# A change to a kernel

A Trainium2 kernel in raw Bass. Each change is traced through the code before it is run; then its result is given, and at the end why.

## The inputs

From the reference program:

~~~python
D_MODEL = 1024
BATCH = 1
SEQ = 1024
DEPTH = 1
ATT_HEADS = 4
ATT_QK_DIM = D_MODEL // 16
ATT_V_DIM = 2 * ATT_QK_DIM
ATT_WIDTH = ATT_HEADS * ATT_V_DIM
Q_COLS = ATT_HEADS * 2 * ATT_QK_DIM
Q_BLOCK = 128
LRU_WIDTH = D_MODEL // 4
LRU_BLOCKS = 4
LRU_BLOCK_DIM = LRU_WIDTH // LRU_BLOCKS
LRU_CONV = 4
LRU_C = 8.0
CONV_WIDTH = D_MODEL // 4
CONV_KERNEL = 31
COL_WIDTHS = (Q_COLS, Q_COLS, ATT_WIDTH, LRU_WIDTH, LRU_WIDTH, CONV_WIDTH, CONV_WIDTH)
IN_COLS = sum(COL_WIDTHS)
SPLIT_POINTS = tuple(sum(COL_WIDTHS[:i + 1]) for i in range(len(COL_WIDTHS) - 1))
V_START = 2 * Q_COLS
V_END = V_START + ATT_WIDTH
D_MIX = ATT_WIDTH + LRU_WIDTH + CONV_WIDTH
N_EXPERTS = 32
TOP_K = 4
D_EXPERT = D_MODEL
SWIGLU_LIMIT = 7.0
SWIGLU_ALPHA = 1.702
MOE_BLOCK = 128
LN_EPS = 1e-5
kernel_name = "hymba_style_diffattn_rglru_conformer_moe_deepnorm"
~~~

The reference program's inputs, by name, type and shape:

~~~text
x: float32 [1, 1024, 1024]
ln_in_g: float32 [1024]
ln_in_b: float32 [1024]
w_in: float32 [1, 1024, 2560]
lam_q1: float32 [1, 64]
lam_k1: float32 [1, 64]
lam_q2: float32 [1, 64]
lam_k2: float32 [1, 64]
subln_g: float32 [1, 128]
lru_conv_w: float32 [1, 4, 256]
lru_conv_b: float32 [1, 256]
lru_wa: float32 [1, 4, 64, 64]
lru_ba: float32 [1, 256]
lru_wx: float32 [1, 4, 64, 64]
lru_bx: float32 [1, 256]
lru_lambda: float32 [1, 256]
cf_conv_w: float32 [1, 31, 256]
cf_conv_b: float32 [1, 256]
cf_ln_g: float32 [1, 256]
cf_ln_b: float32 [1, 256]
w_out: float32 [1, 1024, 1024]
ln1_g: float32 [1, 1024]
ln1_b: float32 [1, 1024]
router_w: float32 [1, 1024, 32]
router_b: float32 [1, 32]
moe_w1: float32 [1, 32, 1024, 2048]
moe_b1: float32 [1, 32, 2048]
moe_w2: float32 [1, 32, 1024, 1024]
moe_b2: float32 [1, 32, 1024]
ln2_g: float32 [1, 1024]
ln2_b: float32 [1, 1024]
~~~

## The kernel

This version passes the check below. Parts that the changes do not touch are left out, as marked.

~~~python
import math
from contextlib import ExitStack
import concourse.bass as bass
from concourse import mybir
F32 = mybir.dt.float32
F32R = mybir.dt.float32r
F16 = mybir.dt.float16
BF16 = mybir.dt.bfloat16
I32 = mybir.dt.int32
U32 = mybir.dt.uint32
ALU = mybir.AluOpType
ACT = mybir.ActivationFunctionType
AX = mybir.AxisListType
P = 128
D = 1024
S = 1024
KT = D // P
TT = S // P
HALF = 512
EPS = 1e-5
ALPHA = 2.0 ** 0.25
HEADS = 4
DK = D // 16
# ... lines 24 to 28 left out
GROUP = D // 4
CT = GROUP // P
LRU_TAPS, CF_TAPS = 4, 31
LRU_C = 8.0
EXPERTS = 32
TOP_K = 4
LIMIT = 7.0
SWIGLU_ALPHA = 1.702
CAP = 256
# ... lines 38 to 44 stand in the diff
TILES = (1, 2)
BIG = 1 << 20
IN_PIECES = ["cf_a", "cf_b", "lru_x", "lru_y", "v0", "v1", "q0", "q1", "k0", "k1"]
IN_COLUMN = {"q0": 0, "q1": 256, "k0": 512, "k1": 768, "v0": 1024, "v1": 1280,
             "lru_x": 1536, "lru_y": 1792, "cf_a": 2048, "cf_b": 2304}
FRONT_SLOTS = 4
# ... lines 51 to 60 stand in the diff
    jobs += [(("mean", h), "dve") for h in range(2)]
    jobs += [(("v", t), "act") for t in (4, 5)]
    jobs += [(("gate", 0, w, h), "act") for w in ("a", "x") for h in range(2)]
    jobs += [(("v", t), "act") for t in (6, 7)]
    jobs += [(("var", h), "act") for h in range(2)]
    jobs += [(("in", "q0", c, h), "act") for c in range(CT) for h in range(2)]
    jobs += [(("gate", 1, w, h), "act") for w in ("a", "x") for h in range(2)]
    jobs += [(("in", p, c, h), "act") for p in ("q1", "k0", "k1") for c in range(CT) for h in range(2)]
    units = [(h, q) for h in range(HEADS) for q in range(TT)]
    for u, (h, q) in enumerate(units):
        jobs += [(("pT", h, q, g), "act") for g in range(q // 4 + 1)]
        if u:
            jobs += [(("o",) + units[u - 1], "dve")]
    jobs += [(("o",) + units[-1], "dve")]
    jobs += [(("oT", h, g), "act") for h in range(HEADS) for g in range(2)]
    for t in range(TT + 1):
        if t < TT:
            jobs += [(("mix", t, c), "dve") for c in range(2)]
        if t:
            jobs += [(("h1T", t - 1, g), "act") for g in range(2)] + [(("logit", t - 1), "dve")]
    jobs += [("rank", "dve")]
    return jobs
def hybrid_layer(nc, x, ln_in_g, ln_in_b, w_in, lam_q1, lam_k1, lam_q2, lam_k2, subln_g,
                 lru_conv_w, lru_conv_b, lru_wa, lru_ba, lru_wx, lru_bx, lru_lambda,
                 cf_conv_w, cf_conv_b, cf_ln_g, cf_ln_b, w_out, ln1_g, ln1_b,
                 router_w, router_b, moe_w1, moe_b1, moe_w2, moe_b2, ln2_g, ln2_b, out):
# ... lines 87 to 89 left out
    for engine in ("act", "dve"):
# ... lines 91 to 94 left out
    h1_rows = nc.dram_tensor("h1_rows", [S, D], F32).ap()
    b1_parts = nc.dram_tensor("b1_parts", [EXPERTS, 2, 2 * D], F32).ap()
    b2_parts = nc.dram_tensor("b2_parts", [EXPERTS, 2, D], F32).ap()
# ... lines 98 to 100 left out
    h1_tiles = h1_rows.rearrange("(t p) d -> p t d", p=P)
# ... lines 102 to 106 left out
    with ctx:
# ... lines 108 to 112 left out
        def sem(name):
            return ctx.enter_context(nc.semaphore(name))
        ring = sb("ring", [P, PIECES, KT * PIECE])
        h_res = sb("h_res", [P, TT, D])
        big = sb("big", [P, KT, S])
        scr = sb("scr", [P, 4, S])
        cfb = sb("cfb", [P, CT, S])
        lrx = sb("lrx", [P, CT, S])
        def slot(s):
            return ring[:, s, :].rearrange("p (k n) -> p k n", k=KT)
        x_in = ring[:, 6:10, :].rearrange("p s (t d) -> p (s t) d", d=D)
        b1_rows = ring[0:EXPERTS, 10, :]
        b2_rows = ring[0:EXPERTS, 11, D:2 * D]
        chan_rows = ring[0:CHAN_ROWS, 11, 0:GROUP]
        dpar_rows = ring[0:2 * KT + 1, 11, GROUP:GROUP + P]
        lam_in = ring[:, 11, HALF:HALF + 4 * DK].rearrange("p (a n) -> p a n", a=4)
        qT = ring[:, 6:8, :].rearrange("p s (h t) -> p (s h) t", h=2)
        kT = ring[:, 8:10, :].rearrange("p s (h t) -> p (s h) t", h=2)
        v = ring[:, 10:12, :].rearrange("p s (t n) -> p (s t) n", n=HALF)
        lry = ring[:, 4, :].rearrange("p (i s) -> p i s", i=CT)
        cfa = ring[:, 5, :].rearrange("p (i s) -> p i s", i=CT)
        pT = ring[:, 5, :].rearrange("p (b k q) -> p b k q", b=2, k=TT)
        hT = big
# ... lines 136 to 138 left out
        xc, ga, gx, mul = (scr[:, i, :] for i in range(4))
        alibi = scr[:, 2, :]
        h1T = big[:, 4, :].rearrange("p (k q) -> p k q", k=KT)
# ... lines 142 to 147 left out
        def alias(name, base, base_name, first, shape):
            row = 4 * math.prod(base.shape[2:])
            return nc.alloc_sbuf_tensor_at(name, shape, F32R, offset=at[base_name] + first * row)
        high = alias("high", ring, "ring", 4, [P, SPLIT, HK, HALF])
        low = alias("low", ring, "ring", 8, [P, SPLIT, HK, HALF])
# ... lines 153 to 162 stand in the diff
        lin = scr[:, 3, :].rearrange("p (t n) -> p t n", t=2)
        pick = scr[:, 2, :].bitcast(F16).rearrange("p (t s) -> p t s", t=TT)
        y_got = big[:, :, :].rearrange("p (b k) s -> p b k s", b=2)
        ident = sb("ident", [P, P])
        eps_t = sb("eps_t", [P, 1])
        pad = sb("pad", [P, 16])
        chan_mean = sb("chan_mean", [P, P])
        before = sb("before", [P, P], BF16)
        ones = sb("ones", [P, P], BF16)
        chan = sb("chan", [P, CT, CHAN_ROWS])
        dpar = sb("dpar", [P, 2 * KT + 1])
        ones_r = sb("ones_r", [P, P], F32R)
        gate_w = sb("gate_w", [P, 2, CT, P])
        router = sb("router", [P, KT, EXPERTS])
        router_bias = sb("router_bias", [P, EXPERTS])
        lam_s = sb("lam_s", [P, 8])
        soft = sb("soft", [P, 6, CT])
        decay = sb("decay", [P, 2, CT])
# ... lines 181 to 221 left out
        iota_g = sb("iota_g", [P, TABLE])
        iota_s = sb("iota_s", [P, CAP], F16)
        token_at = sb("token_at", [P, 2], I32)
        ps = ctx.enter_context(nc.psum_tensor("ps", [P, 8, HALF], F32))
# ... lines 226 to 231 stand in the diff
        w_loaded = [sem(f"w_loaded{i}") for i in range(FRONT_SLOTS)]
        raw_loaded = [sem(f"raw_loaded{i}") for i in range(RAW)]
        norm_loaded = [sem(f"norm_loaded{i}") for i in range(3)]
        const_ready = sem("const_ready")
# ... lines 236 to 257 left out
        soft_s = sem("soft_s")
        lam_s1 = sem("lam_s1")
# ... lines 260 to 274 left out
        h1_stored = sem("h1_stored")
# ... lines 276 to 278 left out
        alpha_ready = sem("alpha_ready")
# ... lines 280 to 287 left out
        high_ready = sem("high_ready")
        low_by_dve = sem("low_by_dve")
        low_by_pool = sem("low_by_pool")
# ... lines 291 to 302 left out
        b1_high = sem("b1_high")
# ... lines 304 to 306 left out
        ones_r_ready = sem("ones_r_ready")
# ... lines 308 to 315 left out
        def by_tiles(eng, left, body):
            with eng.If(left < P + 1):
                body(TILES[0])
            with eng.Else():
                body(TILES[1])
# ... lines 321 to 341 stand in the diff
            eng.wait_ge(job_full, NUMBER[name] + 1)
        def was_read(eng, name):
            eng.wait_ge(read_by[READER[name]], ORDINAL[name] + 1)
        @block.sync
        def _(sp):
            def w_in_piece(i):
                name = IN_PIECES[i]
                if i >= FRONT_SLOTS:
                    full(sp, LAST_USE[IN_PIECES[i - FRONT_SLOTS]])
                c = IN_COLUMN[name]
                sp.dma_start(slot(i % FRONT_SLOTS), w_in_v[:, :, c:c + PIECE]).then_inc(w_loaded[i % FRONT_SLOTS], 16)
            for i in range(4):
                sp.dma_start(x_in[:, 2 * i:2 * i + 2, :], x_tiles[:, 2 * i:2 * i + 2, :]).then_inc(x_loaded[i], 16)
            for i in range(len(IN_PIECES)):
                w_in_piece(i)
                if i == 1:
                    sp.dma_start(norm_rows[:, 0, :], ln_in_g.partition_broadcast(P)).then_inc(norm_loaded[0], 16)
                    sp.dma_start(norm_rows[:, 1, :], ln_in_b.partition_broadcast(P)).then_inc(norm_loaded[0], 16)
            for i in range(4):
                last = max(n for n in range(len(IN_PIECES)) if n % FRONT_SLOTS == i)
                full(sp, LAST_USE[IN_PIECES[last]])
                sp.dma_start(slot(i), w_out_v[:, :, i * PIECE:(i + 1) * PIECE]).then_inc(w_loaded[i], 16)
            full(sp, ("o",) + UNITS[-1])
            sp.wait_ge(score_read, 2 * len(UNITS))
            sp.dma_start(norm_rows[:, 0, :], ln1_g[0].partition_broadcast(P)).then_inc(norm_loaded[1], 16)
            sp.dma_start(norm_rows[:, 1, :], ln1_b[0].partition_broadcast(P)).then_inc(norm_loaded[1], 16)
            def expert_piece(e, n):
                p = n % PIECES
                if p < 8:
                    c, kh = (p // 2 % 2) * D + (p // 4) * HALF, p % 2
                    src = w1_v[e, :, HK * kh:HK * (kh + 1), c:c + HALF]
                else:
                    c, kh = (p % 2) * HALF, (p - 8) // 2
# ... lines 375 to 398 stand in the diff
                sp.wait_ge(out_ready, t + 1)
                sp.dma_start(out_tiles[:, t, :], h_res[:, t, :]).then_inc(out_stored, 16)
            sp.wait_ge(out_stored, 16 * TT)
            sp.wait_ge(h1_stored, 16 * TT)
        @block.gpsimd
        def _(pool):
# ... lines 405 to 409 left out
            step(nc.gpsimd.memset(ident[:, :], 0.0))
            nc.gpsimd.affine_select(out=ident[:, :], in_=ident[:, :], compare_op=ALU.not_equal, fill=1.0,
                                    base=0, pattern=[[-1, P]], channel_multiplier=1).then_inc(const_ready, 1)
            step(nc.gpsimd.memset(gate_w[:, :, :, :], 0.0))
            for w, src in enumerate((lru_wa, lru_wx)):
                for i in range(CT):
                    for b in range(2):
                        pool.dma_start(gate_w[64 * b:64 * b + 64, w, i, 64 * b:64 * b + 64],
                                       src[0, 2 * i + b]).then_inc(gate_w_loaded, 16)
            nc.gpsimd.memset(chan_mean[:, :], 1.0 / GROUP)
            nc.gpsimd.memset(ones_t[:, :], 1.0)
            step(nc.gpsimd.memset(ones[:, :], 1.0))
            nc.gpsimd.affine_select(out=before[:, :], in_=ones[:, :], compare_op=ALU.is_gt, fill=0.0,
# ... lines 423 to 429 left out
            nc.gpsimd.iota(token_no[:, :], pattern=[[P, TT]], base=0, channel_multiplier=1,
                           allow_small_or_imprecise_dtypes=True).then_inc(const_ready, 1)
            pool.wait_ge(b1_high, 1)
            nc.gpsimd.tensor_tensor(b1_split[1], b1_rows, b1_split[0].bitcast(F32), ALU.subtract)
            nc.gpsimd.tensor_tensor(b2_split[1], b2_rows, b2_split[0].bitcast(F32), ALU.subtract).then_inc(b1_low, 1)
            pool.wait_ge(norm_loaded[0], 32)
            full(pool, ("hT", 1, KT - 1))
            for t in range(TT):
                step(nc.gpsimd.tensor_tensor(h_res[:, t, :], h_res[:, t, :], norm_rows[:, 0, :], ALU.mult))
                nc.gpsimd.tensor_tensor(h_res[:, t, :], h_res[:, t, :], norm_rows[:, 1, :],
                                        ALU.add).then_inc(h_rows_ready, 1)
# ... lines 441 to 461 left out
            pool.wait_ge(h1_stored, 16 * TT)
# ... lines 463 to 472 left out
            total = pool.value_load(ends_i[0:1, EXPERTS - 1:EXPERTS], min_val=EXPERTS, max_val=MAX_BLOCKS)
            with pool.Fori(0, total) as g:
# ... lines 475 to 487 left out
                pool.wait_ge(piece_done, g * PIECES + 7)
# ... lines 489 to 494 left out
            pool.wait_ge(xT_read, total * 2 + 2)
            pool.wait_ge(x_got, total * 32 + 32)
            pool.wait_ge(bias_loaded[0], total * 16 + 16)
            pool.wait_ge(y_stored, total * 32 + 32)
# ... lines 499 to 507 left out
        @block.scalar
        def _(act):
            n = [0]
            def step(ins):
# ... lines 512 to 526 stand in the diff
            for dst, src in loads:
                act.dma_start(dst, src).then_inc(params_loaded, 16)
            def finish(ins, name):
                ins.then_inc(read_by["act"], 1)
            act.wait_ge(eps_ready, 1)
            for hf in range(2):
                act.wait_ge(mean_ready, hf + 1)
                nc.scalar.activation(std[:, 4 * hf:4 * hf + 4], mv[:, 4 * hf:4 * hf + 4, 1], ACT.Sqrt,
                                     bias=eps_t[:, 0:1]).then_inc(std_ready, 1)
                act.wait_ge(norm_ready, hf + 1)
# ... lines 537 to 544 stand in the diff
            step(nc.scalar.mul(gain_o[:, :], dpar[:, 2 * KT:2 * KT + 1], 1.0 - LAM_INIT))
            def hT_read(hf, k):
# ... lines 547 to 565 stand in the diff
                full(act, name)
                if p == "cf_a":
                    finish(nc.scalar.copy(cfa[:, c, cols], bank(name)), name)
                elif p == "cf_b":
                    finish(nc.scalar.activation(cfb[:, c, cols], bank(name), ACT.Sigmoid), name)
                elif p == "lru_x":
                    finish(nc.scalar.copy(lrx[:, c, cols], bank(name)), name)
                elif p == "lru_y":
                    finish(nc.scalar.activation(lry[:, c, cols], bank(name), ACT.Gelu_apprx_tanh), name)
                else:
                    dst = qT if p[0] == "q" else kT
                    if (p, c, h) == ("q0", 0, 0):
                        act.wait_ge(b1_stored, 64)
                    finish(nc.scalar.copy(dst[:, 2 * int(p[1]) + c, cols], bank(name)), name)
            def v_read(t):
                full(act, ("v", t))
                finish(nc.scalar.copy(v[:, t, :], bank(("v", t))), None)
            def gate_read(i):
                for w, dst, row in (("a", ga, ROW_BA), ("x", gx, ROW_BX)):
                    for h in range(2):
                        full(act, ("gate", i, w, h))
                        if i and w == "a" and not h:
                            act.wait_ge(lru_ready, i)
                        finish(nc.scalar.activation(dst[:, h * HALF:(h + 1) * HALF], bank(("gate", i, w, h)),
                                                    ACT.Sigmoid, bias=chan[:, i, row:row + 1]), None)
# ... lines 591 to 593 left out
                step(nc.scalar.activation(mul, ga, ACT.Exp, scale=decay[:, 1, i:i + 1]))
                nc.scalar.activation(ga, ga, ACT.Exp, scale=decay[:, 0, i:i + 1]).then_inc(decays, 1)
                act.wait_ge(one_minus, i + 1)
                nc.scalar.activation(mul, mul, ACT.Sqrt).then_inc(root, 1)
            for p in ("cf_a", "cf_b"):
                for c in range(CT):
# ... lines 600 to 605 stand in the diff
            for p in ("lru_x", "lru_y"):
                for c in range(CT):
                    for h in range(2):
                        in_read(p, c, h)
            act.wait_ge(b1_low, 1)
            for i in range(2):
                act.dma_start(b1_parts[:, i, :], b1_split[i].bitcast(F32)).then_inc(b1_stored, 16)
                act.dma_start(b2_parts[:, i, :], b2_split[i].bitcast(F32)).then_inc(b1_stored, 16)
# ... lines 614 to 616 left out
            for h in range(2):
                was_read(act, ("mean", h))
                nc.scalar.activation(cfa[:, :, h * HALF:(h + 1) * HALF], cfb[:, :, h * HALF:(h + 1) * HALF],
# ... lines 620 to 622 left out
            for h in range(2):
                if not h:
                    full(act, ("var", 1))
                finish(nc.scalar.activation(cfa[:, 0, h * HALF:(h + 1) * HALF], bank(("var", h)), ACT.Sqrt,
                                            bias=eps_t[:, 0:1]), None)
            for c in range(CT):
# ... lines 629 to 632 left out
            for i in range(CT):
                nc.scalar.activation(cfb[:, i, :], cfb[:, i, :], ACT.Silu, bias=chan[:, i, ROW_CF_BETA:ROW_CF_BETA + 1],
                                     scale=chan[:, i, ROW_CF_G:ROW_CF_G + 1]).then_inc(cf_ready, 1)
            for p in ("q1", "k0", "k1"):
                for c in range(CT):
                    for h in range(2):
                        in_read(p, c, h)
            def exps(u):
                h, q = UNITS[u]
                act.wait_ge(top_ready, u + 1)
                for c in range(2):
                    m = maps[:, u % 2, c, 0:(q + 1) * P]
                    nc.scalar.activation(m, m, ACT.Exp, bias=ntop[:, u % 2, c:c + 1], scale=SCALE,
                                         accum_out=mass[:, u % 2, c:c + 1]).then_inc(exp_ready, 1)
            def map_read(u):
                h, q = UNITS[u]
                for g in range(q // 4 + 1):
                    k = min(4, q + 1 - 4 * g)
                    full(act, ("pT", h, q, g))
                    finish(nc.scalar.copy(pT[:, u % 2, 4 * g:4 * g + k, :],
                                          bank(("pT", h, q, g))[:, 0:k * P].rearrange("p (k q) -> p k q", q=P)), None)
# ... lines 654 to 660 left out
            for h in range(HEADS):
                for g in range(2):
                    full(act, ("oT", h, g))
                    finish(nc.scalar.activation(oT[:, h, g * HALF:(g + 1) * HALF], bank(("oT", h, g)), ACT.Copy,
                                                scale=gain_o[:, 0:1]), None)
            def h1T_read(t):
                for g in range(2):
                    full(act, ("h1T", t, g))
                    finish(nc.scalar.copy(h1T[:, 4 * g:4 * g + 4, :],
                                          bank(("h1T", t, g)).rearrange("p (k q) -> p k q", q=P)), None)
            for t in range(TT):
# ... lines 672 to 675 left out
                act.wait_ge(mix_norm, t + 1)
                nc.scalar.activation(h_res[:, t, :], h_res[:, t, :], ACT.Identity, bias=shift[:, t:t + 1],
                                     scale=inv[:, t:t + 1]).then_inc(mix_normed, 1)
            h1T_read(TT - 1)
            def split_high(g, n):
# ... lines 681 to 704 stand in the diff
                left = act.value_load(left_i[0:1, bass.ds(g, 1)], min_val=-BIG, max_val=BIG)
                row = act.value_load(row_i[0:1, bass.ds(g, 1)], min_val=0, max_val=S * TOP_K)
                def body(tiles):
                    def sigmoid(c):
                        act.wait_ge(hidden_read, g * 4 + (2 * c + 1))
# ... lines 710 to 713 left out
                    def aT_read_high(c):
                        act.wait_ge(aT_full, g * 2 + (c + 1))
                        dst = act_high[:, HK * c:HK * (c + 1), 0:tiles * P].rearrange("p k (t n) -> p t k n", n=P)
                        src = ps[:, 4 + 2 * c:4 + 2 * c + tiles, :].rearrange("p t (k n) -> p t k n", n=P)
                        nc.scalar.copy(dst, src).then_inc(aT_high_ready, 1)
                    def y_take(c):
                        act.wait_ge(piece_done, g * PIECES + (11 + c))
                        nc.scalar.copy(y_out[:, 0:tiles, c * HALF:(c + 1) * HALF],
                                       ps[:, 2 * c:2 * c + tiles, :]).then_inc(y_read, 1)
                    split_high(g, 4)
                    split_high(g, 5)
                    sigmoid(0)
                    split_high(g, 6)
                    split_high(g, 7)
                    split_high(g, 8)
                    split_high(g, 9)
                    aT_read_high(0)
                    sigmoid(1)
                    split_high(g, 10)
                    split_high(g, 11)
                    for th in range(2):
                        xT_read_high(g + 1, th)
                    split_high(g, 12)
                    aT_read_high(1)
                    split_high(g, 13)
                    act.wait_ge(y_stored, g * 32 + 32)
                    y_take(0)
                    split_high(g, 14)
                    y_take(1)
                    split_high(g, 15)
                    act.wait_ge(y_read, g * 2 + 4)
                    if tiles > 1:
                        act.dma_start(y_rows[bass.ds(row + P, P), :], y_out[:, 1, :]).then_inc(y_stored, 16)
                    else:
                        act.sem_inc(y_stored, 16)
# ... lines 749 to 754 stand in the diff
                nc.scalar.activation(h_res[:, t, :], h_res[:, t, :], ACT.Identity, bias=shift[:, t:t + 1],
                                     scale=inv[:, t:t + 1]).then_inc(fin_normed, 1)
        @block.vector
        def _(dve):
# ... lines 759 to 768 left out
            def finish(ins):
                ins.then_inc(read_by["dve"], 1)
            V.memset(eps_t[:, :], EPS).then_inc(eps_ready, 1)
            def row_stats(src, t):
                for c in range(2):
                    mark(V.bn_stats(stats[:, t % 2, 6 * c:6 * c + 6], src[:, c * HALF:(c + 1) * HALF]))
# ... lines 775 to 779 left out
            for hf in range(2):
                for t in range(4 * hf, 4 * hf + 4):
                    dve.wait_ge(x_loaded[t // 2], 16)
                    last = row_stats(x_in[:, t, :], t)
                    if t % 4 < 3:
                        mark(last)
                    else:
                        last.then_inc(mean_ready, 1)
# ... lines 788 to 793 stand in the diff
                                             scale=1.0, scalar=0.0, op0=ALU.mult, op1=ALU.add,
                                             accum_out=lam_s[:, i:i + 1])
                if i:
# ... lines 797 to 803 stand in the diff
            V.tensor_tensor(soft[:, 0, :], lam_c, soft[:, 4, :], ALU.min).then_inc(soft_s, 1)
            dve.wait_ge(soft_s, 2)
            V.tensor_scalar(soft[:, 2, :], soft[:, 1, :], 1.0, None, ALU.add).then_inc(soft_s, 1)
            dve.wait_ge(soft_s, 4)
            step(V.tensor_scalar(soft[:, 5, :], soft[:, 2, :], -1.0, 1e-30, ALU.add, ALU.max))
            step(V.reciprocal(soft[:, 5, :], soft[:, 5, :]))
            step(V.tensor_tensor(soft[:, 5, :], soft[:, 5, :], soft[:, 3, :], ALU.mult))
            step(V.scalar_tensor_tensor(soft[:, 2, :], soft[:, 2, :], 1.0, soft[:, 5, :], ALU.is_equal, ALU.add))
            step(V.tensor_tensor(soft[:, 2, :], soft[:, 2, :], soft[:, 1, :], ALU.mult))
            step(V.scalar_tensor_tensor(soft[:, 2, :], soft[:, 4, :], 0.0, soft[:, 2, :], ALU.max, ALU.add))
            V.tensor_scalar(decay[:, 0, :], soft[:, 2, :], -LRU_C, None, ALU.mult)
            V.tensor_scalar(decay[:, 1, :], soft[:, 2, :], -2.0 * LRU_C, None, ALU.mult).then_inc(decay_ready, 1)
            dve.wait_ge(lam_s1, 2)
# ... lines 817 to 829 stand in the diff
            settle()
            def tap(out_t, in_t, i, row, back, first_bias=None):
                w = chan[:, i, row:row + 1]
                if first_bias is not None:
                    return V.tensor_scalar(out_t, in_t, w, chan[:, i, first_bias:first_bias + 1], ALU.mult, ALU.add)
                return V.scalar_tensor_tensor(out_t[:, back:], in_t[:, :S - back], w, out_t[:, back:], ALU.mult, ALU.add)
            for j in range(CF_TAPS):
                for i in range(CT):
# ... lines 838 to 850 left out
            def lru(i):
                dve.wait_ge(decays, i + 1)
                step(V.tensor_scalar(mul, mul, -1.0, 1.0, ALU.mult, ALU.add))
                V.tensor_scalar(mul, mul, 1e-30, None, ALU.max).then_inc(one_minus, 1)
                step(V.tensor_tensor(gx, gx, xc, ALU.mult))
                dve.wait_ge(root, i + 1)
                step(V.tensor_tensor(gx, gx, mul, ALU.mult))
                step(V.tensor_tensor_scan(lrx[:, i, :], ga, gx, 0.0, ALU.mult, ALU.add))
                V.tensor_tensor(lrx[:, i, :], lrx[:, i, :], lry[:, i, :], ALU.mult).then_inc(lru_ready, 1)
            was_read(dve, ("in", "lru_y", 1, 1))
            dve.wait_ge(h_rows_ready, TT)
            lru_conv(0)
            for h in range(2):
                full(dve, ("mean", h))
                cols = slice(h * HALF, (h + 1) * HALF)
                mark(V.tensor_tensor(cfb[:, 0, cols], cfb[:, 0, cols], bank(("mean", h)), ALU.subtract))
# ... lines 867 to 892 left out
            def combine(u):
# ... lines 894 to 899 left out
                V.scalar_tensor_tensor(maps[:, u % 2, 0, 0:nk], maps[:, u % 2, 1, 0:nk], coef[:, u % 2, :],
                                       maps[:, u % 2, 0, 0:nk], ALU.mult, ALU.add).then_inc(map_ready, 1)
            def o_read(u):
# ... lines 903 to 907 left out
                V.tensor_tensor_reduce(out=sq_out[:, :], in0=o, in1=o, scale=1.0, scalar=0.0, op0=ALU.mult,
                                       op1=ALU.add, accum_out=o_sq[:, u:u + 1]).then_inc(o_ready, 1)
# ... lines 910 to 924 left out
            def mix_read(t):
# ... lines 926 to 931 left out
                row_stats(h_res[:, t, :], t).then_inc(mix_mean, 1)
# ... lines 933 to 938 left out
                V.tensor_tensor(h_res[:, t, :], h_res[:, t, :], norm_rows[:, 1, :], ALU.add).then_inc(h1_ready, 1)
# ... lines 940 to 954 left out
            def pick_block(g, expert):
                own = rank_of[:, bass.ds(expert, 1), :].rearrange("p e t -> p (e t)")
                V.tensor_scalar(rank_now[:, :], own, offset_f[:, bass.ds(g, 1)], None, ALU.add).then_inc(rank_step, 1)
# ... lines 958 to 1032 left out
            dve.wait_ge(low_by_dve, 3)
            total = dve.value_load(ends_i[0:1, EXPERTS - 1:EXPERTS], min_val=EXPERTS, max_val=MAX_BLOCKS)
            with dve.Fori(0, total) as g:
                left = dve.value_load(left_i[0:1, bass.ds(g, 1)], min_val=-BIG, max_val=BIG)
                after = dve.value_load(expert_i[0:1, bass.ds(g + 1, 1)], min_val=0, max_val=EXPERTS - 1)
                def body(tiles):
                    def clip(c, part):
                        dve.wait_ge(piece_done, g * PIECES + (4 * c + 2 * part + 2))
                        dst = (glu, lin)[part]
                        V.tensor_scalar(dst[:, 0:tiles, :], ps[:, 2 * part:2 * part + tiles, :], LIMIT,
                                        -LIMIT if part else None, ALU.min,
                                        ALU.max if part else ALU.bypass).then_inc(hidden_read, 1)
                    def product(c):
# ... lines 1046 to 1050 left out
                        V.scalar_tensor_tensor(lin[:, 0:tiles, :], lin[:, 0:tiles, :], 1.0, sig[:, 0:tiles, :],
                                               ALU.add, ALU.mult).then_inc(act_rows, 1)
                    def aT_read_low(c):
                        dve.wait_ge(aT_high_ready, g * 2 + (c + 1))
                        part = act_low[:, HK * c:HK * (c + 1), 0:tiles * P].rearrange("p k (t n) -> p t k n", n=P)
                        src = ps[:, 4 + 2 * c:4 + 2 * c + tiles, :].rearrange("p t (k n) -> p t k n", n=P)
                        rounded = act_high[:, HK * c:HK * (c + 1), 0:tiles * P].bitcast(F32)\
                            .rearrange("p k (t n) -> p t k n", n=P)
                        V.tensor_tensor(part, src, rounded, ALU.subtract).then_inc(aT_read, 1)
# ... lines 1060 to 1072 left out
                    split_low(dve, V, g, 10)
                    xT_read_low(g + 1)
                    split_low(dve, V, g, 12)
                    aT_read_low(1)
                    split_low(dve, V, g, 13)
# ... lines 1078 to 1086 stand in the diff
                                                    h_res[:, t, :], ALU.mult, ALU.add))
                    row_stats(h_res[:, t, :], t).then_inc(summed, 1)
                    dve.wait_ge(summed, t + 1)
                    dve.wait_ge(fin_std, t + 1)
                    norm_terms(t, t + 1).then_inc(fin_norm, 1)
                if t:
                    dve.wait_ge(fin_normed, t)
                    step(V.tensor_tensor(h_res[:, t - 1, :], h_res[:, t - 1, :], norm_rows[:, 0, :], ALU.mult))
                    V.tensor_tensor(h_res[:, t - 1, :], h_res[:, t - 1, :], norm_rows[:, 1, :], ALU.add).then_inc(out_ready, 1)
        @block.tensor
        def _(pe):
            T = nc.tensor
            def begin(name):
                if NUMBER[name] >= 4:
                    was_read(pe, JOBS[NUMBER[name] - 4][0])
# ... lines 1102 to 1112 stand in the diff
                    begin(("hT", hf, k))
                    for t in range(4):
                        if not k:
                            pe.wait_ge(normed, 4 * hf + t + 1)
                        last = T.transpose(bank(("hT", hf, k))[:, t * P:(t + 1) * P],
                                           h_res[:, 4 * hf + t, k * P:(k + 1) * P], ident[:, :])
                    end(last)
# ... lines 1120 to 1123 left out
            def in_write(p, c, h):
                name = ("in", p, c, h)
                w = loaded(p)
                begin(name)
                for k in range(KT):
                    last = T.matmul(bank(name), w[:, k, c * P:(c + 1) * P], hT[:, k, h * HALF:(h + 1) * HALF],
                                    start=k == 0, stop=k == KT - 1)
                end(last)
            def v_write(t):
                begin(("v", t))
                for c in range(2):
                    w = loaded(f"v{c}")
                    for k in range(KT):
                        last = T.matmul(bank(("v", t))[:, c * PIECE:(c + 1) * PIECE], hT[:, k, t * P:(t + 1) * P],
                                        w[:, k, :], start=k == 0, stop=k == KT - 1)
                end(last)
            def gate_write(i):
                pe.wait_ge(gate_w_loaded, 16 * 2 * CT * 2)
                pe.wait_ge(xc_ready, i + 1)
                for w, wn in enumerate(("a", "x")):
                    for h in range(2):
                        begin(("gate", i, wn, h))
                        end(T.matmul(bank(("gate", i, wn, h)), gate_w[:, w, i, :], xc[:, h * HALF:(h + 1) * HALF],
                                     start=True, stop=True))
            def channel_sum(kind, src):
                for h in range(2):
                    begin((kind, h))
                    if kind == "var":
                        pe.wait_ge(squared, h + 1)
                    for i in range(CT):
                        last = T.matmul(bank((kind, h)), chan_mean[:, :], src[:, i, h * HALF:(h + 1) * HALF],
                                        start=i == 0, stop=i == CT - 1)
                    end(last)
            hT_write(0)
            was_read(pe, ("hT", 0, KT - 1))
            was_read(pe, ("hT", 0, KT - 2))
            for p in ("cf_a", "cf_b"):
                for c in range(CT):
                    in_write(p, c, 0)
# ... lines 1163 to 1168 stand in the diff
            for p in ("lru_x", "lru_y"):
                for c in range(CT):
                    for h in range(2):
                        in_write(p, c, h)
            for t in range(4):
                v_write(t)
            pe.wait_ge(const_ready, 2)
# ... lines 1176 to 1183 left out
            for c in range(CT):
# ... lines 1185 to 1187 left out
            for p in ("q1", "k0", "k1"):
                for c in range(CT):
                    for h in range(2):
                        in_write(p, c, h)
            def scores(u):
                h, q = UNITS[u]
                for c in range(2):
                    if u:
                        pe.wait_ge(score_read, 2 * (u - 1) + c + 1)
                    for b in range(q // 4 + 1):
                        nk = min(HALF, (q + 1) * P - b * HALF)
                        last = T.matmul(ps[:, 2 * c + b, 0:nk], qT[DK * c:DK * (c + 1), h, q * P:(q + 1) * P],
                                        kT[DK * c:DK * (c + 1), h, b * HALF:b * HALF + nk], start=True, stop=True)
# ... lines 1201 to 1236 left out
            def mix_write(t):
                for c in range(2):
                    begin(("mix", t, c))
                    for i in (2 * c, 2 * c + 1):
                        if not t:
                            pe.wait_ge(w_loaded[i], BEFORE[i])
                        for k in range(KT):
                            src = oT[:, k, :] if k < 4 else lrx[:, k - 4, :] if k < 6 else cfb[:, k - 6, :]
# ... lines 1245 to 1262 left out
            pe.wait_ge(cf_ready, CT)
            pe.wait_ge(lru_ready, CT)
# ... lines 1265 to 1271 left out
            for t in range(TT + 1):
                dst = bank("rank")[:, t * EXPERTS:(t + 1) * EXPERTS]
# ... lines 1274 to 1295 left out
            pe.wait_ge(ones_r_ready, 1)
            pe.wait_ge(tables_ready, 1)
            total = pe.value_load(ends_i[0:1, EXPERTS - 1:EXPERTS], min_val=EXPERTS, max_val=MAX_BLOCKS)
            with pe.Fori(0, total) as g:
                left = pe.value_load(left_i[0:1, bass.ds(g, 1)], min_val=-BIG, max_val=BIG)
                def body(tiles):
                    def piece(p):
# ... lines 1303 to 1315 left out
                        for t in range(tiles):
                            dst = ps[:, 2 * part + t, :]
# ... lines 1318 to 1379 left out
~~~

## The check

Each version is built for the chip and then run in the instruction-level simulator with its race detector on. The run must end, and the outputs must be finite and agree with the reference within bounds. A version can fail by a data race, a semaphore race, a deadlock, NaN or inf, wrong values, a read of memory that it has not written, or a refusal by the build. The simulator fills memory that was never written with NaN and refuses most reads of bytes that still belong to an earlier tile.

## Change 1, to the kernel above

~~~diff
--- before.py
+++ after.py
@@ -38,7 +38,8 @@
 PIECE = 256
 HK = KT // 2
 PIECES = 12
-RAW = 3
+RAW = 6
+POOL_TURN = 3
 SPLIT = 4
 MAX_BLOCKS = (S * TOP_K + EXPERTS * CAP) // CAP
 TABLE = MAX_BLOCKS + 1
@@ -51,10 +52,10 @@
 ROW_LRU_W, ROW_LRU_B, ROW_BA, ROW_BX, ROW_LAMBDA = 0, 4, 5, 6, 7
 ROW_CF_W, ROW_CF_B, ROW_CF_G, ROW_CF_BETA, CHAN_ROWS = 8, 39, 40, 41, 42
 def evacuation_jobs():
-    jobs = [("chan", "act"), ("dpar", "act")]
+    jobs = [("dpar", "act")]
     jobs += [(("hT", 0, k), "act" if k % 2 else "dve") for k in range(KT)]
     jobs += [(("in", p, c, 0), "act") for p in ("cf_a", "cf_b") for c in range(CT)]
-    jobs += [(("hT", 1, k), "act" if k % 2 else "dve") for k in range(KT)]
+    jobs += [(("hT", 1, k), "act" if k % 2 else "dve") for k in range(KT)] + [("chan", "act")]
     jobs += [(("in", p, c, 1), "act") for p in ("cf_a", "cf_b") for c in range(CT)]
     jobs += [(("in", p, c, h), "act") for p in ("lru_x", "lru_y") for c in range(CT) for h in range(2)]
     jobs += [(("v", t), "act") for t in range(4)]
@@ -153,10 +154,11 @@
         xT_high, xT_low, act_high, act_low = (
             alias(name, big, "big", 2 * i, [P, KT, CAP]) for i, name in enumerate(("xT_high", "xT_low", "act_high", "act_low")))
         bias_now = alias("bias_now", cfb, "cfb", 0, [P, 2, 2, HALF])
-        raw = ring[:, 0:RAW, :].rearrange("p s (k n) -> p s k n", k=HK)
+        raw = [ring[:, i, :].rearrange("p (k n) -> p k n", k=HK) for i in range(3)] + \
+            [h_res[:, 2 * i:2 * i + 2, :].rearrange("p a (b n) -> p (a b) n", n=HALF) for i in range(3)]
         b1_split = [low[0:EXPERTS, i].rearrange("p k n -> p (k n)") for i in range(2)]
         b2_split = [high[0:EXPERTS, 2].rearrange("p k n -> p (k n)")[:, i * D:(i + 1) * D] for i in range(2)]
-        x_rows = ring[:, RAW, :].rearrange("p (t d) -> p t d", d=D)
+        x_rows = ring[:, 3, :].rearrange("p (t d) -> p t d", d=D)
         y_out = lrx
         glu = scr[:, 0, :].rearrange("p (t n) -> p t n", t=2)
         sig = scr[:, 1, :].rearrange("p (t n) -> p t n", t=2)
@@ -226,6 +228,7 @@
         def bank(name):
             return ps[:, 4 + NUMBER[name] % 4, :]
         x_loaded = [sem(f"x_loaded{i}") for i in range(4)]
+        dpar_loaded = sem("dpar_loaded")
         params_loaded = sem("params_loaded")
         gate_w_loaded = sem("gate_w_loaded")
         gather_go = sem("gather_go")
@@ -321,21 +324,21 @@
         LAST_USE = {p: ("v", TT - 1) if p[0] == "v" else ("in", p, CT - 1, 1) for p in IN_PIECES}
         USES = [sum(n % FRONT_SLOTS == i for n in range(len(IN_PIECES))) for i in range(FRONT_SLOTS)]
         BEFORE = [16 * (uses + 1) for uses in USES]
-        PARAM_LOADS = 16 * 20
+        PARAM_LOADS = 16 * 17
         def by_pool(n):
-            return n % RAW == RAW - 1
+            return n % POOL_TURN == POOL_TURN - 1
         def raw_count(g, n):
             return g * (16 * PIECES // RAW) + 16 * (n // RAW + 1)
         def high_count(g, n):
             return g * PIECES + (n + 1)
         def wait_low(eng, g, n):
             if by_pool(n):
-                eng.wait_ge(low_by_pool, g * (PIECES // RAW) + (n // RAW + 1))
+                eng.wait_ge(low_by_pool, g * (PIECES // POOL_TURN) + (n // POOL_TURN + 1))
             else:
-                eng.wait_ge(low_by_dve, g * (2 * PIECES // RAW) + (2 * (n // RAW) + n % RAW + 1))
+                eng.wait_ge(low_by_dve, g * (2 * PIECES // POOL_TURN) + (2 * (n // POOL_TURN) + n % POOL_TURN + 1))
         def split_low(eng, ops, g, n):
             eng.wait_ge(high_ready, high_count(g, n))
-            ops.tensor_tensor(low[:, n % SPLIT], raw[:, n % RAW], high[:, n % SPLIT].bitcast(F32),
+            ops.tensor_tensor(low[:, n % SPLIT], raw[n % RAW], high[:, n % SPLIT].bitcast(F32),
                               ALU.subtract).then_inc(low_by_pool if by_pool(n) else low_by_dve, 1)
         block = ctx.enter_context(nc.Block())
         def full(eng, name):
@@ -375,24 +378,30 @@
                     src = w2_v[e, :, HK * kh:HK * (kh + 1), c:c + HALF]
                 if not isinstance(e, int):
                     src = src.rearrange("a p k n -> (a p) k n")
-                sp.dma_start(raw[:, n % RAW], src).then_inc(raw_loaded[n % RAW], 16)
+                sp.dma_start(raw[n % RAW], src).then_inc(raw_loaded[n % RAW], 16)
             for t in range(TT):
                 sp.wait_ge(h1_ready, t + 1)
                 sp.dma_start(h1_tiles[:, t, :], h_res[:, t, :]).then_inc(h1_stored, 16)
             full(sp, ("mix", TT - 1, 1))
-            for n in range(RAW):
+            for n in range(3):
                 expert_piece(0, n)
-            wait_low(sp, 0, 0)
-            expert_piece(0, RAW)
+            sp.wait_ge(h1_stored, 16 * TT)
+            full(sp, ("h1T", TT - 1, 1))
+            for n in range(3, RAW):
+                expert_piece(0, n)
             sp.wait_ge(tables_ready, 1)
             total = sp.value_load(ends_i[0:1, EXPERTS - 1:EXPERTS], min_val=EXPERTS, max_val=MAX_BLOCKS)
             with sp.Fori(0, total) as g:
                 now = sp.value_load(expert_i[0:1, bass.ds(g, 1)], min_val=0, max_val=EXPERTS - 1)
                 after = sp.value_load(expert_i[0:1, bass.ds(g + 1, 1)], min_val=0, max_val=EXPERTS - 1)
-                for n in range(RAW + 1, RAW + 1 + PIECES):
+                for n in range(RAW, RAW + PIECES):
                     wait_low(sp, g, n - RAW)
                     expert_piece(bass.ds(now if n < PIECES else after, 1), n)
             sp.wait_ge(y_stored, total * 32 + 32)
+            for i in range(RAW):
+                sp.wait_ge(raw_loaded[i], total * 32 + 16)
+            for i in range(4):
+                sp.dma_start(h_res[:, 2 * i:2 * i + 2, :], h1_tiles[:, 2 * i:2 * i + 2, :]).then_inc(x_loaded[i], 16)
             sp.dma_start(norm_rows[:, 0, :], ln2_g[0].partition_broadcast(P)).then_inc(norm_loaded[2], 16)
             sp.dma_start(norm_rows[:, 1, :], ln2_b[0].partition_broadcast(P)).then_inc(norm_loaded[2], 16)
             for t in range(TT):
@@ -512,15 +521,17 @@
                 n[0] += 1
                 ins.then_inc(act_step, 1)
                 act.wait_ge(act_step, n[0])
+            for dst, src in ((dpar_rows[0:KT, :], ln_in_g.rearrange("(k p) -> k p", p=P)),
+                             (dpar_rows[KT:2 * KT, :], ln_in_b.rearrange("(k p) -> k p", p=P)),
+                             (dpar_rows[2 * KT:2 * KT + 1, :], subln_g)):
+                act.dma_start(dst, src).then_inc(dpar_loaded, 16)
             loads = [
                 (chan_rows[ROW_LRU_W:ROW_LRU_W + LRU_TAPS, :], lru_conv_w[0]), (chan_rows[ROW_LRU_B:ROW_LRU_B + 1, :], lru_conv_b),
                 (chan_rows[ROW_BA:ROW_BA + 1, :], lru_ba), (chan_rows[ROW_BX:ROW_BX + 1, :], lru_bx),
                 (chan_rows[ROW_LAMBDA:ROW_LAMBDA + 1, :], lru_lambda),
                 (chan_rows[ROW_CF_W:ROW_CF_W + CF_TAPS, :], cf_conv_w[0]), (chan_rows[ROW_CF_B:ROW_CF_B + 1, :], cf_conv_b),
                 (chan_rows[ROW_CF_G:ROW_CF_G + 1, :], cf_ln_g), (chan_rows[ROW_CF_BETA:ROW_CF_BETA + 1, :], cf_ln_b),
-                (dpar_rows[0:KT, :], ln_in_g.rearrange("(k p) -> k p", p=P)),
-                (dpar_rows[KT:2 * KT, :], ln_in_b.rearrange("(k p) -> k p", p=P)),
-                (dpar_rows[2 * KT:2 * KT + 1, :], subln_g), (b1_rows, moe_b1[0]), (b2_rows, moe_b2[0]),
+                (b1_rows, moe_b1[0]), (b2_rows, moe_b2[0]),
                 (router[:, :, :], router_w[0].rearrange("(k p) e -> p k e", p=P)),
                 (router_bias[:, :], router_b[0].partition_broadcast(P)),
             ] + [(lam_in[:, i, :], a[0].partition_broadcast(P)) for i, a in enumerate((lam_q1, lam_k1, lam_q2, lam_k2))]
@@ -537,8 +548,6 @@
                 for t in range(4 * hf, 4 * hf + 4):
                     nc.scalar.activation(h_res[:, t, :], x_in[:, t, :], ACT.Identity, bias=shift[:, t:t + 1],
                                          scale=inv[:, t:t + 1]).then_inc(normed, 1)
-            full(act, "chan")
-            finish(nc.scalar.copy(chan[:, :, :], bank("chan")[:, 0:CT * CHAN_ROWS].rearrange("p (i r) -> p i r", i=CT)), "chan")
             full(act, "dpar")
             finish(nc.scalar.copy(dpar[:, :], bank("dpar")[:, 0:2 * KT + 1]), "dpar")
             act.wait_ge(read_by["act"], ORDINAL["dpar"] + 1)
@@ -547,19 +556,8 @@
                 full(act, ("hT", hf, k))
                 finish(nc.scalar.activation(hT[:, k, hf * HALF:(hf + 1) * HALF], bank(("hT", hf, k)), ACT.Identity,
                                             bias=dpar[:, KT + k:KT + k + 1], scale=dpar[:, k:k + 1]), None)
-            lam_c = chan[:, :, ROW_LAMBDA]
-            act.wait_ge(soft_s, 1)
-            nc.scalar.activation(soft[:, 1, :], soft[:, 0, :], ACT.Exp).then_inc(soft_s, 1)
-            act.wait_ge(soft_s, 3)
-            nc.scalar.activation(soft[:, 3, :], soft[:, 2, :], ACT.Ln).then_inc(soft_s, 1)
-            act.wait_ge(lam_s1, 1)
-            nc.scalar.activation(lam_s[:, 2:4], lam_s[:, 0:2], ACT.Exp).then_inc(lam_s1, 1)
             for k in range(1, KT, 2):
                 hT_read(0, k)
-            nc.scalar.copy(b1_split[0], b1_rows)
-            nc.scalar.copy(b2_split[0], b2_rows).then_inc(b1_high, 1)
-            act.wait_ge(const_ready, 2)
-            nc.scalar.copy(ones_r[0:2, :], ones[0:2, :]).then_inc(ones_r_ready, 1)
             def in_read(p, c, h):
                 name = ("in", p, c, h)
                 cols = slice(h * HALF, (h + 1) * HALF)
@@ -600,6 +598,20 @@
                     in_read(p, c, 0)
             for k in range(1, KT, 2):
                 hT_read(1, k)
+            full(act, "chan")
+            finish(nc.scalar.copy(chan[:, :, :], bank("chan")[:, 0:CT * CHAN_ROWS].rearrange("p (i r) -> p i r", i=CT)), "chan")
+            act.wait_ge(params_loaded, PARAM_LOADS)
+            lam_c = chan[:, :, ROW_LAMBDA]
+            act.wait_ge(soft_s, 1)
+            nc.scalar.activation(soft[:, 1, :], soft[:, 0, :], ACT.Exp).then_inc(soft_s, 1)
+            act.wait_ge(soft_s, 3)
+            nc.scalar.activation(soft[:, 3, :], soft[:, 2, :], ACT.Ln).then_inc(soft_s, 1)
+            act.wait_ge(lam_s1, 1)
+            nc.scalar.activation(lam_s[:, 2:4], lam_s[:, 0:2], ACT.Exp).then_inc(lam_s1, 1)
+            nc.scalar.copy(b1_split[0], b1_rows)
+            nc.scalar.copy(b2_split[0], b2_rows).then_inc(b1_high, 1)
+            act.wait_ge(const_ready, 2)
+            nc.scalar.copy(ones_r[0:2, :], ones[0:2, :]).then_inc(ones_r_ready, 1)
             for p in ("cf_a", "cf_b"):
                 for c in range(CT):
                     in_read(p, c, 1)
@@ -681,24 +693,21 @@
                 act.wait_ge(raw_loaded[n % RAW], raw_count(g, n))
                 if n >= SPLIT:
                     act.wait_ge(piece_done, g * PIECES + (n - SPLIT + 1))
-                nc.scalar.copy(high[:, n % SPLIT], raw[:, n % RAW]).then_inc(high_ready, 1)
+                nc.scalar.copy(high[:, n % SPLIT], raw[n % RAW]).then_inc(high_ready, 1)
             def xT_read_high(g, th):
                 act.wait_ge(xT_full, g * 2 + (th + 1))
                 nc.scalar.copy(xT_high[:, :, th * P:(th + 1) * P],
                                ps[:, 4 + 2 * th:6 + 2 * th, :].rearrange("p b (k n) -> p (b k) n", n=P))\
                     .then_inc(xT_high_ready, 1)
-            for n in range(RAW):
+            for n in range(3):
                 split_high(0, n)
             act.wait_ge(gate_diff, 1)
             nc.scalar.activation(gates[:, :, :], gates[:, :, :], ACT.Exp).then_inc(gate_exp, 1)
             nc.scalar.copy(pad[:, 3:4], eps_t[:, :]).then_inc(y_read, 2)
             nc.scalar.copy(pad[:, 4:5], eps_t[:, :]).then_inc(y_stored, 32)
-            split_high(0, RAW)
+            split_high(0, 3)
             for th in range(2):
                 xT_read_high(0, th)
-            act.wait_ge(h1_stored, 16 * TT)
-            for t in range(TT):
-                nc.scalar.mul(h_res[:, t, :], h_res[:, t, :], ALPHA).then_inc(alpha_ready, 1)
             act.wait_ge(tables_ready, 1)
             total = act.value_load(ends_i[0:1, EXPERTS - 1:EXPERTS], min_val=EXPERTS, max_val=MAX_BLOCKS)
             with act.Fori(0, total) as g:
@@ -749,6 +758,9 @@
                     act.dma_start(y_rows[bass.ds(row, P), :], y_out[:, 0, :]).then_inc(y_stored, 16)
                 by_tiles(act, left, body)
             for t in range(TT):
+                act.wait_ge(x_loaded[t // 2], 32)
+                nc.scalar.mul(h_res[:, t, :], h_res[:, t, :], ALPHA).then_inc(alpha_ready, 1)
+            for t in range(TT):
                 act.wait_ge(summed, t + 1)
                 nc.scalar.activation(std[:, t:t + 1], mv[:, t, 1:2], ACT.Sqrt, bias=eps_t[:, 0:1]).then_inc(fin_std, 1)
                 act.wait_ge(fin_norm, t + 1)
@@ -788,6 +800,14 @@
                 dve.wait_ge(mean_ready, hf + 1)
                 dve.wait_ge(std_ready, hf + 1)
                 norm_terms(4 * hf, 4 * hf + 4).then_inc(norm_ready, 1)
+            was_read(dve, "dpar")
+            def hT_read(hf, k):
+                full(dve, ("hT", hf, k))
+                finish(V.tensor_scalar(hT[:, k, hf * HALF:(hf + 1) * HALF], bank(("hT", hf, k)),
+                                       dpar[:, k:k + 1], dpar[:, KT + k:KT + k + 1], ALU.mult, ALU.add))
+            for hf in range(2):
+                for k in range(0, KT, 2):
+                    hT_read(hf, k)
             dve.wait_ge(params_loaded, PARAM_LOADS)
             for i in range(2):
                 ins = V.tensor_tensor_reduce(out=sq_out[:, 0:DK], in0=lam_in[:, 2 * i, :], in1=lam_in[:, 2 * i + 1, :],
@@ -797,7 +817,6 @@
                     ins.then_inc(lam_s1, 1)
                 else:
                     step(ins)
-            was_read(dve, "dpar")
             was_read(dve, "chan")
             lam_c = chan[:, :, ROW_LAMBDA]
             step(V.tensor_scalar(soft[:, 4, :], lam_c, -1.0, None, ALU.mult))
@@ -817,13 +836,6 @@
             step(V.tensor_tensor(lam_s[:, 4:5], lam_s[:, 3:4], lam_s[:, 2:3], ALU.subtract))
             step(V.tensor_scalar(lam_s[:, 5:6], lam_s[:, 4:5], -LAM_INIT, None, ALU.add))
             neg_lam = lam_s[:, 5:6]
-            def hT_read(hf, k):
-                full(dve, ("hT", hf, k))
-                finish(V.tensor_scalar(hT[:, k, hf * HALF:(hf + 1) * HALF], bank(("hT", hf, k)),
-                                       dpar[:, k:k + 1], dpar[:, KT + k:KT + k + 1], ALU.mult, ALU.add))
-            for hf in range(2):
-                for k in range(0, KT, 2):
-                    hT_read(hf, k)
             was_read(dve, ("in", "cf_b", 1, 1))
             for i in range(CT):
                 mark(V.tensor_tensor(cfa[:, i, :], cfa[:, i, :], cfb[:, i, :], ALU.mult))
@@ -1078,9 +1090,9 @@
                     split_low(dve, V, g, 15)
                 by_tiles(dve, left, body)
             dve.wait_ge(norm_loaded[2], 32)
-            dve.wait_ge(alpha_ready, TT)
             for t in range(TT + 1):
                 if t < TT:
+                    dve.wait_ge(alpha_ready, t + 1)
                     for k in range(TOP_K):
                         dve.wait_ge(got[4 * (t % 2) + k], 16 * (t // 2 + 1))
                         step(V.scalar_tensor_tensor(h_res[:, t, :], y_got[:, t % 2, k, :], gates[:, t, k:k + 1],
@@ -1102,11 +1114,7 @@
             def end(ins):
                 ins.then_inc(job_full, 1)
             pe.wait_ge(const_ready, 1)
-            pe.wait_ge(params_loaded, PARAM_LOADS)
-            for i in range(CT):
-                last = T.transpose(bank("chan")[:, i * CHAN_ROWS:(i + 1) * CHAN_ROWS], chan_rows[:, i * P:(i + 1) * P],
-                                   ident[0:CHAN_ROWS, 0:CHAN_ROWS])
-            end(last)
+            pe.wait_ge(dpar_loaded, 48)
             end(T.transpose(bank("dpar")[:, 0:2 * KT + 1], dpar_rows, ident[0:2 * KT + 1, 0:2 * KT + 1]))
             def hT_write(hf):
                 for k in range(KT):
@@ -1163,6 +1171,12 @@
             hT_write(1)
             was_read(pe, ("hT", 1, KT - 1))
             was_read(pe, ("hT", 1, KT - 2))
+            pe.wait_ge(params_loaded, PARAM_LOADS)
+            begin("chan")
+            for i in range(CT):
+                last = T.transpose(bank("chan")[:, i * CHAN_ROWS:(i + 1) * CHAN_ROWS], chan_rows[:, i * P:(i + 1) * P],
+                                   ident[0:CHAN_ROWS, 0:CHAN_ROWS])
+            end(last)
             for p in ("cf_a", "cf_b"):
                 for c in range(CT):
                     in_write(p, c, 1)
~~~

### Trace

1. Hunks in order.
- `RAW` 3→6, new `POOL_TURN = 3`.
- The jobs list puts `dpar` first and `chan` after `hT 1`, which renumbers the PSUM banks.
- `raw` becomes a list: ring slots 0-2, then three pairs of `h_res` tiles. `x_rows` stays at ring slot 3.
- New semaphore `dpar_loaded`; `PARAM_LOADS` 20→17 loads.
- `wait_low`, `split_low` use `POOL_TURN`.
- SP: prologue loads 0-2, then 3-5 into `h_res`; the loop loads 6..17; afterwards `h_res` is reloaded from `h1_tiles` on `x_loaded`.
- ACT: dpar DMAs first; the chan copy and soft/lam/b1/ones_r work move after `hT_read(1, k)`; the alpha scaling moves after the loop.
- DVE: hT reads come before the lam/soft work; `alpha_ready` is waited per tile.
- PE: waits for dpar only; the chan transpose comes after `hT_write(1)`.

2. Job numbering. dpar is 0, hT0 1-8, cf 9-12, hT1 13-20, chan 21. PE issues in that order. `begin("chan")` waits for job 17, `("hT",1,4)`, which DVE reads. Chan's bank is 4+21%4=5, the same as job 17's. ACT's order is dpar, odd hT0, cf, odd hT1, chan, which matches its list order, so the ordinals agree. The dpar transpose needs no `begin`, since its number is below 4.

3. Parameter counts. The load list held 9 chan rows, 3 dpar, 2 bias, 2 router and 4 lam, 20 in all. Three moved, leaving 17, and `dpar_loaded` gets 3×16=48, the value PE waits for. Both close.

4. Does the moved front work deadlock? DVE reads all even hT before lam. hT1 needs PE, whose `begin` waits need ACT's cf reads, and those no longer sit behind `soft_s`. ACT then copies chan and waits `soft_s` 1. DVE gets there via `was_read(dve, "chan")`. The exchange 1→2→3→4 then follows, and `lam_s1` 1 comes from DVE's second reduce, before the chan wait. Pool waits for `b1_high`, which ACT gives after those; ACT's `b1_low` wait comes later still. No cycle.

5. Are ring bytes in slots 10 and 11 overwritten before their late reads? `v` covers slots 10-11. ACT writes `v` only after `act.wait_ge(b1_low, 1)`, so Pool has read `b1_rows` and `b2_rows`. Chan rows were read before `full(act, "chan")` returned, and lam rows before `lam_s1`. `b1_split` and `b2_split` land in slots 8-9 and 6, over `x_in`; ACT's `normed` writes, the last readers of `x_in`, precede the hT transposes that feed its later waits. ACT uses `chan` as a bias after waiting `soft_s`, which DVE gives only after `was_read(dve, "chan")`. Closed.

6. Loading counts. Piece n of block g has global index 12g+n and slot n%6, since 12%6=0. `raw_count(g,n)` = 32g+16(n//6+1). For g=0: n=4 gives 16, n=6 gives 32, n=15 gives 48. SP's loads into slot 3 for g=0 are pieces 3, 9, 15, giving 16, 32, 48. After `total` blocks each slot has 1+2·total loads, and `total * 32 + 16` matches.

7. Slot reuse inside the loop. Piece n waits `wait_low(sp, g, n - RAW)`, the low part of the slot's previous occupant. Low runs after its `high_ready`, so both readers are done. For n=6: piece 0, DVE count 1. For n=8: piece 2, Pool count 1. For n=17: piece 11, `low_by_pool` 4. With `POOL_TURN`, per block there are 4 Pool and 8 DVE increments, so the counts line up with `split_low`. DVE's `low_by_dve` wait for 3 matches pieces 0, 1, 3.

8. First write of weights into `h_res`. SP waits `h1_stored` for all tiles, so the stores have read `h_res`, and `full(sp, ("h1T", TT - 1, 1))`, so PE's last transposes have read it. `h1_ready` per tile covers DVE's final write. ACT's old in-place scaling is gone from here. Closed, as far as the printed readers go.

9. Reload of `h_res` after the loop. `x_loaded` already stood at 16, and the new DMA makes it 32; ACT waits 32 and scales, and DVE waits `alpha_ready` t+1. `h1_tiles` was stored earlier. The new data chain is ordered. Question: has every reader of `raw[3]`, `raw[4]`, `raw[5]` finished when the reload starts?

10. Take the last block, g = total-1. SP loads pieces 6..17. Pieces 16 and 17 go to slots 4 and 5; no `split_high` or `split_low` beyond 15 appears, and their landing is covered by `raw_loaded`. Pieces 12-14 use ring slots, not touched by the reload. Piece 15 uses slot 15%6=3, which is `h_res[:, 0:2, :]`. Its readers are `split_high(g, 15)` on ACT and, as 15%3=0, `split_low(dve, V, g, 15)` on DVE, both in the last block too.

11. SP's waits before `sp.dma_start(h_res[:, 0:2, :], ...)`:
- the last `wait_low` covers pieces up to 11 only;
- `raw_loaded[3]` says piece 15 has arrived, not that it has been read;
- `y_stored` at `total * 32 + 32` is met when ACT's last two increments arrive.

ACT issues the stores after `act.wait_ge(y_read, g * 2 + 4)`, where `y_read` comes from `y_take(0)` and `y_take(1)`. Both takes precede `split_high(g, 15)`, so the wait does not attest that the copy of piece 15 has finished. DMA dispatch belongs to the sequencer; the Trainium skill's page on PSUM says a sequencer instruction waits only for earlier ones to be dispatched, not completed.

12. Could DVE's read be ordered by another path? `split_low` 15 waits `high_ready`, reads `raw[3]` and increments `low_by_dve`. SP waits on that semaphore only for counts through piece 11. DVE's own post-loop wait, `norm_loaded[2]`, follows from SP and not the reverse. Neither `y_stored` nor any other SP wait depends on DVE's piece 15. So the DMA write of `h_res[:, 0:2, :]` and DVE's read of the same bytes have no order, on every run. Before the change the slot lay in the ring and nothing refilled it after the loop.

13. Would something fail earlier? Steps 2-9 close everything before the loop's end. Even if timing let the read win, the missing edge remains for a race detector. The bytes lost would be those of a prefetched piece that no block uses, so wrong values are not the expected sign; an overlap of a DMA write with DVE (and ACT) reads of slot 3 is. The forecast is a data race at the reload of `h_res` tiles 0 and 1.

Verdict before the run: it fails with a data race (chance of passing: 10 in 100).

### Result

The version failed with a data race.

~~~text
RaceCondition: Single-core race (core 0)
WRITE(h_res) without proper synchronization with prior op READ(h_res) which is DVE instruction #1416, but this WRITE is only synchronized with DVE instructions through #1414. The current op is SDMA packets on HWDGE queue of SP (qSPDynamicHW) engines 0,1,2,3,4,5,6,7,8,9,10,11,12,13,14,15 (#432 on engine 0).
Prior Instruction I-2743 : DVE TensorTensor wait:S[high_ready]>=R[DVE_tmp_2740] out=[dt.float32r@low_50_set+6144:[[8192, 128], [1, 2048]]] in=[dt.float32@h_res_set:[[8192, 128], [1, 2048]], dt.float32@high_49_set+6144:[[8192, 128], [1, 2048]]] op=AluOpType.subtract  update:S[low_by_dve]++1
Current Instruction I-276 :  SP DMACopy wait:S[raw_loaded5]>=R[SP_tmp_268] out=[dt.float32@h_res_set:[[8192, 128], [1024, 2], [1, 1024]]] in=[dt.float32@h1_rows_set:[[1024, 128], [131072, 2], [1, 1024]]] queue=qSPDynamicHW mode=Copy oob_is_err=True cce_op=AluOpType.bypass single_packet=False ant_dge_precooked=True  update:S[x_loaded0]+=16
~~~

## Trying a fix

Steps 10 to 12 found it. The message's READ subtracts with `high_49_set+6144` (piece slot 3) from the start of `h_res_set`, as piece 15 does; the WRITE on `x_loaded0` refills those tiles. SP must wait for piece 15's `low_by_dve` increment, count `total * 8 + 3`.

~~~diff
--- before.py
+++ after.py
@@ -401,4 +401,5 @@
             for i in range(RAW):
                 sp.wait_ge(raw_loaded[i], total * 32 + 16)
+            wait_low(sp, total, 3)
             for i in range(4):
                 sp.dma_start(h_res[:, 2 * i:2 * i + 2, :], h1_tiles[:, 2 * i:2 * i + 2, :]).then_inc(x_loaded[i], 16)
~~~

`wait_low(sp, total, 3)` asks for `total * 8 + 3`, which is the 3 prologue increments plus 8 per block, so it is reachable and final. DVE's piece 15 follows ACT's copy through `high_ready`, so both readers are ordered. Slots 4 and 5 last held pieces 10 and 11, already waited for. DVE needs nothing from SP's reload to get there, so no deadlock arises. A second fault in the left-out lines remains the main risk. Chance of passing: 88 in 100.

The patched version passed the check.

The run confirms that the wait ends and that, with it, the refill draws no report; the patched version was not run on a chip. The patch cures the fault. The forecast's "Slots 4 and 5 last held pieces 10 and 11" is false: those were last read there, while pieces 16 and 17 arrived later; the `raw_loaded` waits cover their landing. Only the reload of tiles 0 and 1 needs the wait. SP issues in program order, so the wait before that first reload also orders the other three; they would be free of it only if they were issued before the wait.

## Why change 1 failed

The rule, from the message, is that a DMA write must be ordered after every earlier engine read of its bytes; here, with DVE reading and SP issuing the write, by a wait or by a chain of waits. A wait for the arrival of the data that was read does not give that order.

In the kernel before the change `raw` lay in ring slots 0 to 2, and nothing reloaded `h_res`.

On a chip the order is missing as well, but by the printed lines the late reader only splits a prefetched piece that no later block consumes, and the refill's data is unaffected. Output harm is therefore unlikely (not run).

The trace in hindsight. The forecast was right, and for the real cause: steps 10 to 12 decide it, and they hold.

Recounted and correct: chan is job 21 in bank 5, `dpar_loaded` 48, 17 parameter loads, `raw_loaded` at 32·total+16, and `low_by_pool` 4 for piece 11.

The message settles step 12's doubt about another path to DVE: none was found. It does not settle step 11's claim about ACT's copy of piece 15, since it names only DVE; nor does the patched version, whose one wait orders both readers. Step 13's remark that the lost bytes go unused rests partly on PE lines left out. Step 8 is limited to the printed readers; the patched version's pass brought no second fault to light there.

To carry over. When a prefetch buffer is moved into memory that is refilled after the loop, check that the refill is ordered after the readers of the last prefetched pieces, including those no block uses; a wait on their arrival does not order those reads.
